# A change to a kernel

A Trainium2 kernel in Tile. Each change is traced through the code before it is run; then its result is given, and at the end why.

## The inputs

From the reference program:

~~~python
D_MODEL = 1024
BATCH = 1
SEQ = 2048
DEPTH = 1
DEC_BATCH = 8
DEC_SEQ = 1
PAST_LEN = 2048
PAGE_SIZE = 128
HEAD_DIM = 64
ATTN_HEADS = 8
ATTN_KV_HEADS = 2
WINDOW = 128
N_BUCKETS = 32
MAX_DISTANCE = 128
GLA_HEADS = 4
GLA_DK = 64
GLA_DV = 128
GLA_RANK = 16
GLA_TAU = 16.0
GLA_CHUNK = 64
ATTN_WIDTH = ATTN_HEADS * HEAD_DIM
GLA_WIDTH = GLA_HEADS * GLA_DV
MIX_WIDTH = ATTN_WIDTH + GLA_WIDTH
D_FF = -(-8 * D_MODEL // (3 * 256)) * 256
SPLIT_SIZES = (ATTN_WIDTH, ATTN_KV_HEADS * HEAD_DIM, ATTN_KV_HEADS * HEAD_DIM,
               GLA_HEADS * GLA_DK, GLA_HEADS * GLA_DK, GLA_WIDTH, GLA_WIDTH, GLA_RANK)
IN_WIDTH = sum(SPLIT_SIZES)
EPS = 1e-6
kernel_name = "hymba_swa_sink_gla_decode_step"
_drawn_inputs = setup_inputs
def setup_inputs(seed: int = 0) -> dict:
    key = jax.random.key(seed)
    ks = jax.random.split(key, 20)
    wb = min(WINDOW, PAST_LEN)
    def nrm(k, shape, scale):
        return scale * jax.random.normal(k, shape, jnp.float32)
    return {
        "x_prompt": nrm(ks[0], (BATCH, SEQ, D_MODEL), 1.0),
        "x_sample": nrm(ks[1], (DEC_BATCH, DEC_SEQ, D_MODEL), 1.0),
        "cache_k": nrm(ks[2], (DEPTH, DEC_BATCH, wb, ATTN_KV_HEADS, HEAD_DIM), 1.0),
        "cache_v": nrm(ks[3], (DEPTH, DEC_BATCH, wb, ATTN_KV_HEADS, HEAD_DIM), 1.0),
        "state_gla": nrm(ks[4], (DEPTH, DEC_BATCH, GLA_HEADS, GLA_DK, GLA_DV), 0.3),
        "attn_norm_g": 1.0 + nrm(ks[5], (DEPTH, D_MODEL), 0.1),
        "w_in": nrm(ks[6], (DEPTH, D_MODEL, IN_WIDTH), D_MODEL ** -0.5),
        "q_norm_g": 1.0 + nrm(ks[7], (DEPTH, HEAD_DIM), 0.1),
        "k_norm_g": 1.0 + nrm(ks[8], (DEPTH, HEAD_DIM), 0.1),
        "attn_sinks": nrm(ks[9], (DEPTH, ATTN_HEADS), 0.5),
        "rel_bias": nrm(ks[10], (N_BUCKETS, ATTN_HEADS), 0.5),
        "w_gla_gate2": nrm(ks[11], (DEPTH, GLA_RANK, GLA_HEADS * GLA_DK), GLA_RANK ** -0.5),
        "b_gla_gate": nrm(ks[12], (DEPTH, GLA_HEADS * GLA_DK), 0.1),
        "gla_norm_g": 1.0 + nrm(ks[13], (DEPTH, GLA_DV), 0.1),
        "w_o": nrm(ks[14], (DEPTH, MIX_WIDTH, D_MODEL), MIX_WIDTH ** -0.5),
        "ffn_norm_g": 1.0 + nrm(ks[15], (DEPTH, D_MODEL), 0.1),
        "w_gate": nrm(ks[16], (DEPTH, D_MODEL, D_FF), D_MODEL ** -0.5),
        "w_up": nrm(ks[17], (DEPTH, D_MODEL, D_FF), D_MODEL ** -0.5),
        "w_down": nrm(ks[18], (DEPTH, D_FF, D_MODEL), D_FF ** -0.5),
    }
def setup_inputs(seed=0):
    import zlib
    import numpy as np
    out = dict(_drawn_inputs(seed))
    spreads = {}
    factors = {'q_norm_g': 5.025, 'attn_sinks': 23.607}
    for name, (base, spread) in spreads.items():
        noise = np.random.default_rng([zlib.crc32(name.encode()), seed]).standard_normal(out[name].shape)
        drawn = base * np.exp(spread * noise) if base else spread * noise
        out[name] = jnp.asarray(drawn.astype(out[name].dtype))
    for name, factor in factors.items():
        out[name] = (out[name] * factor).astype(out[name].dtype)
    return out
~~~

## The kernel

This version passes the check below. Parts that the changes do not touch are left out, as marked.

~~~python
import math
from contextlib import ExitStack
import numpy as np
import concourse.bass as bass
import concourse.tile as tile
from concourse import mybir
from concourse.masks import make_identity
from concourse._compat import with_exitstack
F32 = mybir.dt.float32
F32R = mybir.dt.float32r
BF16 = mybir.dt.bfloat16
U8 = mybir.dt.uint8
# ... lines 13 to 15 left out
PSUM = bass.MemoryType.PSUM
DRAM = bass.MemoryType.DRAM
P = 128
D = 1024
KD = 8
NT = 2048
NB = NT // P
ND = 8
HD = 64
DFF = 2816
NF = DFF // P
IN_W = 2320
EPS = 1e-6
NEG = -1.0e30
# ... lines 30 to 37 stand in the diff
def hymba_kernel(ctx: ExitStack, tc: tile.TileContext, I, O, X=None, phases=3):
    nc = tc.nc
    X = X or {}
    def pool(stack, name, bufs, **kw):
        return stack.enter_context(tc.tile_pool(name=name, bufs=bufs, reuse_waits="tile", **kw))
    const = ctx.enter_context(tc.tile_pool(name="const", bufs=1))
    dram = ctx.enter_context(tc.tile_pool(name="dram", bufs=1, space=DRAM))
    small = ctx.enter_context(tc.tile_pool(name="small", bufs=6))
    ext_d = dram.tile([8, 384], F32, name="ext_d")
    nT_d = [dram.tile([P, 2, KD, 256], F32, name=f"nT_d{i}") for i in range(NB // 2)]
    mix_d = [dram.tile([P, 2, KD, P], F32, name=f"mix_d{i}") for i in range(NB)]
    lr_d = [dram.tile([16, 256], F32, name=f"lr_d{i}") for i in range(NB // 2)]
    vdec_d = dram.tile([ND, 512], F32, name="vdec_d")
    rdec_d = dram.tile([ND, 512], F32, name="rdec_d")
    r_d = [dram.tile([P, 512], F32, name=f"r_d{i}") for i in range(NB)]
    nc.scalar.preload_act_table_set("natural_log_exp_and_others")
    ident = const.tile([P, P], F32, name="ident")
    make_identity(nc, ident)
# ... lines 56 to 59 left out
    nTdec = const.tile([P, KD, 40], F32R, name="nTdec")
    mixdec = const.tile([P, KD, 40], F32R, name="mixdec")
    nc.gpsimd.memset(nTdec.bitcast(F32), 0.0)
    nc.gpsimd.memset(mixdec.bitcast(F32), 0.0)
    lrTdec = const.tile([16, ND], F32, name="lrTdec")
    w2 = const.tile([16, 256], F32, name="w2")
    gg = const.tile([P, 1], F32, name="gg")
    bT = const.tile([P, 2], F32, name="bT")
    nbT = const.tile([P, 2], F32, name="nbT")
    def split(h, l, src, eng=None):
        nc.scalar.copy(h, src)
        (eng or nc.vector).tensor_tensor(l, src, h.bitcast(F32), ALU.subtract)
    def fold(ps, w, pool):
        t = pool.tile([P, 512], F32, tag="rt", name="fold", bufs=1)[:ND]
# ... lines 74 to 83 stand in the diff
        nc.vector.tensor_scalar(v[:n, :cols], ss, scale, EPS, ALU.mult, ALU.add)
        nc.gpsimd.tensor_tensor(r[:n, :cols], v[:n, :cols], nhalf[:n, :cols], ALU.pow)
        return r[:n, :cols]
    def rstd_fast(ss, n, scale, cols):
        v = small.tile([P, 16], F32, tag="rf_v", name="rf_v")
        y = small.tile([P, 16], F32, tag="rf_y", name="rf_y")
        t = small.tile([P, 16], F32, tag="rf_t", name="rf_t")
        v, y, t = v[:n, :cols], y[:n, :cols], t[:n, :cols]
        nc.vector.tensor_scalar(v, ss, scale, EPS, ALU.mult, ALU.add)
        nc.scalar.activation(y, v, AF.Ln, scale=2.0 ** -44)
        nc.scalar.activation(y, y, AF.Exp, scale=-0.5, bias=lnb[:n])
        nc.vector.scalar_tensor_tensor(t, v, -0.5, y, ALU.mult, ALU.mult)
        nc.vector.tensor_tensor(t, t, y, ALU.mult)
        nc.vector.scalar_tensor_tensor(y, t, 1.5, y, ALU.add, ALU.mult)
        return y
    def norm_T(xt, n, gB, dst, junk, ps_pool, ps_tag, out=None):
        ss = small.tile([P, 1], F32, tag="ss", name="ss")
        nc.scalar.activation(junk, xt[:n].rearrange("p (k t) -> p k t", k=KD), AF.Square, accum_out=ss[:n])
        r = rstd(ss[:n], n, 1.0 / D)
        out = xt if out is None else out
        nc.vector.scalar_tensor_tensor(out[:n], xt[:n], r[:, 0:1], gB[:n], ALU.mult, ALU.mult)
        for hf in range(2):
            ps = ps_pool.tile([P, 512], F32, tag=ps_tag, name="ps_nT")
            for c in range(4):
                k = 4 * hf + c
                nc.tensor.transpose(ps[:, c * n:(c + 1) * n], out[:n, k * P:(k + 1) * P], ident[:n, :n])
            pv = ps[:, :4 * n].rearrange("p (c t) -> p c t", c=4)
            split(*dst(slice(4 * hf, 4 * hf + 4)), pv)
    with ExitStack() as ph:
        pc = pool(ph, "a_const", 1)
        sp = pool(ph, "a_s", 3)
        wl = pool(ph, "a_wl", 2)
# ... lines 116 to 118 left out
        wk = pool(ph, "a_wk", 2)
# ... lines 120 to 122 left out
        acc = pool(ph, "a_acc", 2, space=PSUM)
        trp = pool(ph, "a_tr", 2, space=PSUM)
        scp = pool(ph, "a_sc", 1, space=PSUM)
        ppp = pool(ph, "a_pp", 2, space=PSUM)
        aux = pool(ph, "a_aux", 1, space=PSUM)
# ... lines 128 to 138 left out
        def load_wq(k, nk):
            wr = stage().rearrange("p (k n) -> p k n", k=2)[:, :nk]
            nc.sync.dma_start(wr, w_in[:, k:k + nk, 0:512])
            split(WA[:, 0, k:k + nk, 0:512], WA[:, 1, k:k + nk, 0:512], wr)
        def load_wkv(k):
            wr = stage().rearrange("p (k n) -> p k n", k=4)
            nc.sync.dma_start(wr, w_in[:, k:k + 4, 512:768])
            split(WA[:, 0, k:k + 4, 512:768], WA[:, 1, k:k + 4, 512:768], wr)
        def load_lr():
            wr = sp.tile([P, KD, 16], F32, tag="S", name="wlr")
            nc.sync.dma_start(wr, w_in[:, :, 2304:2320])
            split(WA[:, 0, :, 768:784], WA[:, 1, :, 768:784], wr)
        def load_wr(k):
            wr = stage()
# ... lines 153 to 172 left out
            ps = acc.tile([P, 512], F32, tag="acc", name="ps_d")
# ... lines 174 to 178 left out
            ps = acc.tile([P, 512], F32, tag="acc", name="ps_dd")
# ... lines 180 to 222 left out
            nT = nTp.tile([P, 2, KD, P], F32R, tag="nT", name="nT")
# ... lines 224 to 233 left out
            ks = rp.tile([P, 272], F32, tag="ks", name="ks", bufs=2)
# ... lines 235 to 247 left out
            ps = trp.tile([P, 512], F32, tag="tr", name="ps_q")
# ... lines 249 to 256 left out
            ps = trp.tile([P, 512], F32, tag="tr", name="ps_k")
# ... lines 258 to 274 left out
        def attend(b):
# ... lines 276 to 283 left out
            S = []
# ... lines 285 to 316 left out
                po = aux.tile([P, 512], F32, tag="aux", name="po")
                for kt in kts:
                    ps = ppp.tile([P, 512], F32, tag="pp", name="ps_p")
# ... lines 320 to 331 left out
        def decode_a():
            with ExitStack() as decs:
# ... lines 334 to 348 left out
                pks = rp.tile([P, 272], F32, tag="ks", name="pks", bufs=2)
# ... lines 350 to 358 left out
                ps = aux.tile([P, 512], F32, tag="aux", name="ps_dq")
# ... lines 360 to 376 left out
                    ps = trp.tile([P, 512], F32, tag="tr", name="ps_dk")
# ... lines 378 to 391 left out
                ps = aux.tile([P, 512], F32, tag="aux", name="ps_sk")
# ... lines 393 to 396 left out
                ps = aux.tile([P, 512], F32, tag="aux", name="ps_dt")
# ... lines 398 to 408 left out
                ps = aux.tile([P, 512], F32, tag="aux", name="ps_dp")
# ... lines 410 to 413 left out
                ps = aux.tile([P, 512], F32, tag="aux", name="ps_do")
# ... lines 415 to 422 left out
                for v in range(2):
                    rows = slice(v * 64, (v + 1) * 64)
                    src = ps[rows, 0:64].rearrange("p (n h) -> p h n", h=8)[:, 4 * v:4 * v + 4, :]
                    split(mixdec[rows, 0:4, 0:ND], mixdec[rows, 0:4, 32:40], src)
        def make_bias():
            with tc.tile_pool(name="a_ext", bufs=1) as ep:
# ... lines 429 to 435 left out
                ps = aux.tile([P, 512], F32, tag="aux", name="ps_ext")
# ... lines 437 to 443 left out
                    ps = ppp.tile([P, 512], F32, tag="pp", name="ps_rev")
# ... lines 445 to 464 left out
        for b in range(NB):
            if b + 2 < NB:
                front(b + 2)
            if 1 < b + 1 < NB:
                project(b + 1)
                if b + 1 < NB - 2:
                    project_r(b + 1)
            attend(b)
            if b >= 1:
                next(dec, None)
            if b == 3:
                nc.sync.dma_start(gg, I["gla_norm_g"].rearrange("o d -> d o"))
                nc.sync.dma_start(w2, I["w_gla_gate2"][0])
                for p in range(2):
                    nc.sync.dma_start(bT[:, p:p + 1], I["b_gla_gate"][0:1, p * P:(p + 1) * P].rearrange("o d -> d o"))
                nc.gpsimd.tensor_scalar(nbT, bT, -1.0, None, ALU.mult)
                for nm_, cache in (("k_win_sample", "cache_k"), ("v_win_sample", "cache_v")):
                    nc.sync.dma_start(O[nm_][0, :, 0:P - 1].rearrange("n t h d -> n t (h d)"),
                                      I[cache][0, :, 1:P].rearrange("n t h d -> n t (h d)"))
        project_r(NB - 2)
# ... lines 485 to 494 stand in the diff
        v = wr.rearrange("p (k n) -> p k n", k=2)
        if k0 >= 4:
            return [(v, w_o[k0 * P:(k0 + 2) * P, cols].rearrange("(k p) n -> p k n", p=P))]
        return [(v[64 * h:64 * h + 64], w_o[h * 256 + k0 * 64:h * 256 + (k0 + 2) * 64, cols]
                 .rearrange("(k p) n -> p k n", p=64)) for h in range(2)]
    def add_h(h, n, dh, ps):
        hv = h[:n, dh * 512:(dh + 1) * 512]
        nc.vector.tensor_tensor(hv, ps[:n], hv, ALU.add)
        if n == ND:
# ... lines 504 to 510 stand in the diff
        wl = pool(ph, "b_wl", 2)
        dp = pool(ph, "b_dec", 1)
        lp = pool(ph, "b_lm", 1)
        gtp = pool(ph, "b_gt", 2)
# ... lines 515 to 520 stand in the diff
        acc = pool(ph, "b_acc", 2, space=PSUM)
        lvp = pool(ph, "b_lv", 2, space=PSUM)
        pop = pool(ph, "b_po", 1, space=PSUM)
        pstp = pool(ph, "b_pst", 1, space=PSUM)
        WV = wbv.tile([P, 2, KD, 512], F32R, name="WV")
        WQ1 = wq1.tile([P, 2 * KD * 256 + 128], F32R, name="WQ1")[:, 0:2 * KD * 256].rearrange("p (s k n) -> p s k n", s=2, k=KD // 2)
        W3 = wq0.tile([P, 2, KD // 2, 512], F32R, name="W3")
        def wq(i, k, nk=1):
            W = (W3, WQ1)[k // 4]
            return W[:, i, k % 4] if nk == 1 else W[:, i, k % 4:k % 4 + nk]
        def wv(i, k, nk=1):
            return WV[:, i, k] if nk == 1 else WV[:, i, k:k + nk]
        w_in = I["w_in"][0].rearrange("(k p) n -> p k n", p=P)
        def load_wv(k):
            wr = wraw.tile([P, 2, 512], F32, tag="wr", name="wrb")
            loads.append(nc.sync.dma_start(wr, w_in[:, k:k + 2, 1280:1792]))
            split(WV[:, 0, k:k + 2], WV[:, 1, k:k + 2], wr)
        loads = []
        with tc.tile_pool(name="b_stage", bufs=2, side="right", reuse_waits="tile") as stg:
            for k in range(KD):
                wr = stg.tile([P, 512], F32, tag="wr", name="wrq")
                loads.append(nc.sync.dma_start(wr, w_in[:, k, 768:1280]))
                split(wq(0, k), wq(1, k), wr)
        wraw = pool(ph, "b_wraw", 3, side="right")
# ... lines 545 to 572 left out
        def front_b(pp):
            W = 264 if pp == 0 else 256
            nT = zT[:, :, :, 0:264] if pp % 2 == 0 else zT[:, :, :, 264:520]
# ... lines 576 to 585 left out
            for o in range(4):
                ps = acc.tile([P, 512], F32, tag="acc", name="ps_qk")
                for k in range(KD):
                    cs = slice(o * P, (o + 1) * P)
# ... lines 590 to 597 left out
            def gates():
                la = gtp.tile([P, 528], F32, tag="la", name="la", bufs=1)
                t = gtp.tile([P, 528], F32, tag="Bt", name="Bt")
                def parts(x, p):
                    return [x[:, p * 256:(p + 1) * 256]] + ([x[:, 512 + p * ND:512 + (p + 1) * ND]] if pp == 0 else [])
                for p in range(2):
                    if p == 0 or pp == 0:
                        bank = acc.tile([P, 512], F32, tag="acc", name="ps_g")
# ... lines 606 to 622 left out
                    ps = acc.tile([P, 512], F32, tag="acc", name="ps_v")
# ... lines 624 to 650 left out
        def gla_b(pp):
# ... lines 652 to 693 left out
            ps = aux.tile([P, 512], F32, tag="aux", name="ps_d")
# ... lines 695 to 711 left out
            ps = aux.tile([P, 512], F32, tag="aux", name="ps_kd")
# ... lines 713 to 717 left out
            for c in range(2):
# ... lines 719 to 722 left out
                for p in range(2):
                    g = 2 * p + c
                    last = p == 1
# ... lines 726 to 747 left out
                ss = small.tile([P, 4], F32, tag="ss4", name="ss4")
# ... lines 749 to 756 left out
                ps = aux.tile([P, 512], F32, tag="aux", name="ps_m")
# ... lines 758 to 764 left out
        def decode_b():
# ... lines 766 to 778 left out
                    ps = aux.tile([P, 512], F32, tag="aux", name="ps_bo")
# ... lines 780 to 794 left out
            yield
            r = wl.tile([P, 512], F32, tag="r", name="rd", bufs=3)[:ND]
            nc.sync.dma_start(r, rdec_d)
            o2 = dp.tile([P, 32], F32, name="o2")
            nc.vector.tensor_tensor(o2, oT, oT, ALU.mult)
            ps = aux.tile([P, 512], F32, tag="aux", name="ps_b2")
            nc.tensor.matmul(ps[:, 0:32], ones, o2, start=True, stop=True)
            rr = rstd(ps[:, 0:32], P, 1.0 / P, 32)
            nc.vector.tensor_tensor(oT, oT, rr, ALU.mult)
            ps = aux.tile([P, 512], F32, tag="aux", name="ps_br")
            for hh in range(4):
                nc.tensor.transpose(ps[:, hh * ND:(hh + 1) * ND], r[:ND, hh * P:(hh + 1) * P], ident[:ND, :ND])
            mT = dp.tile([P, 4, ND], F32, name="mT")
# ... lines 808 to 852 stand in the diff
            gla_b(pp)
# ... lines 854 to 1031 stand in the diff
    n = np.maximum(dist, 0)
    nf = np.maximum(n, 1).astype(np.float32)
    large = 16 + (np.log(nf / 16) / np.float32(math.log(MAX_DISTANCE / 16)) * 16).astype(np.int32)
    bucket = np.where(n < 16, n, np.minimum(large, N_BUCKETS - 1))
    valid = (dist >= 0) & (dist < 128)
    t = np.zeros((33, 384), np.float32)
    t[bucket[valid], m[valid]] = 1.0
    t[32, ~valid] = NEG
    return t
def _lmask():
    s = np.arange(P)[:, None]
    cols = []
    for H in LEVELS:
        j = np.arange(64)[None, :] // H
        cols.append(((s // (2 * H)) == j) & ((s % (2 * H)) < H))
    return np.concatenate(cols, 1).astype(np.float32)
_INS = ["x_prompt", "x_sample", "cache_k", "cache_v", "state_gla", "attn_norm_g", "w_in", "q_norm_g", "k_norm_g",
        "attn_sinks", "rel_bias", "w_gla_gate2", "b_gla_gate", "gla_norm_g", "w_o", "ffn_norm_g", "w_gate", "w_up", "w_down"]
# ... lines 1050 to 1052 left out
def kernel(**inputs):
# ... lines 1054 to 1056 left out
    arrays, I, O = {}, {}, {}
    consts = {"c_onehot": _onehot(), "c_lmask": _lmask(), "c_flip": np.ascontiguousarray(np.eye(P, dtype=np.float32)[::-1])}
    for name in _INS + list(consts):
        a = np.ascontiguousarray(consts[name] if name in consts else inputs[name])
        arrays[f"in_{name}_dram"] = a
        I[name] = nc.dram_tensor(f"in_{name}_dram", a.shape, mybir.dt.from_np(a.dtype), kind="ExternalInput").ap()
    for name, shape in _OUTS:
        O[name] = nc.dram_tensor(f"out_{name}_dram", shape, F32, kind="ExternalOutput").ap()
# ... lines 1065 to 1068 left out
~~~

## The check

Each version is built for the chip and then run in the instruction-level simulator with its race detector on. The run must end, and the outputs must be finite and agree with the reference within bounds. A version can fail by a data race, a semaphore race, a deadlock, NaN or inf, wrong values, a read of memory that it has not written, or a refusal by the build. The simulator fills memory that was never written with NaN and refuses most reads of bytes that still belong to an earlier tile. Tile gives a tile its slot at its first write; tiles of one tag take their slots in the order in which the code first writes them, while other ready work may be reordered; a deadlock over slots is found when the kernel is built. The race detector takes semaphore waits and drains, with what follows from them, as order. Queue order serves between TensorE's matmuls and transposes, except in the row-tile case below; on another engine it does not order a compute instruction's write after an earlier compute instruction's read, whatever the distance. It also counts as data races, when nothing orders them, two engines on one PSUM bank and 32-partition quadrant, reads included; two matmuls from different row tiles of one tiling mode into one bank and quadrant; and two Pool instructions in which different Q7 cores both read or both write the same 16 partitions, the cores being counted from each operand's start partition. A wait on an engine's compute instruction covers its earlier compute instructions. Most reads of SBUF or PSUM bytes last written under another tensor's name are refused, padding included.

## Change 1, to the kernel above

~~~diff
--- before.py
+++ after.py
@@ -30,8 +30,11 @@
 N_BUCKETS = 32
 MAX_DISTANCE = 128
 LEVELS = (64, 32, 16, 8, 4, 2, 1)
-HALVES = ((0, 256), (256, 520))
-GROUPS = ((0, 8), (8, 16), (16, 22))
+NP = NF // 2
+GROUPS = ((0, 3), (3, 6), (6, 9), (9, 11))
+WIDTHS = (512, 516)
+PIECES = (((0, 512),), ((0, 258), (258, 516)))
+PRODS = ("P1", "P6", "P2", "P7", "P5", "P4", "P3")
 def bcast_rows(ap_1d, n, parts=P):
     return bass.AP(ap_1d.tensor, ap_1d.offset, [[0, parts], [1, n]])
 @with_exitstack
@@ -74,10 +77,10 @@
         nc.scalar.copy(t[:, :w], ps[32:40, :w])
         nc.vector.tensor_tensor(t[:, :w], ps[0:ND, :w], t[:, :w], ALU.add)
         return t
-    def mm3(ps, lh, ll, rh, rl, start, stop):
-        nc.tensor.matmul(ps, lh, rh, start=start, stop=False)
-        nc.tensor.matmul(ps, lh, rl, start=False, stop=False)
-        nc.tensor.matmul(ps, ll, rh, start=False, stop=stop)
+    def mm3(ps, lh, ll, rh, rl, start, stop, more=False):
+        nc.tensor.matmul(ps, lh, rh, start=start, stop=False, skip_group_check=more)
+        nc.tensor.matmul(ps, lh, rl, start=False, stop=False, skip_group_check=more)
+        nc.tensor.matmul(ps, ll, rh, start=False, stop=stop, skip_group_check=more)
     def rstd(ss, n, scale, cols=1):
         v = small.tile([P, 32], F32, tag="rs_v", name="rs_v")
         r = small.tile([P, 32], F32, tag="rs_r", name="rs_r")
@@ -485,10 +488,11 @@
         project_r(NB - 1)
     if phases < 2:
         return dict(mix=mix_d, nT=nT_d, mixdec=mixdec)
-    late = pool(ctx, "late", 1, side="right")
-    zT = late.tile([P, 2, KD, 520], F32R, name="zT")
-    h_d = [dram.tile([P, D], F32, name=f"h_d{i}") for i in range(4)]
+    h_d = [dram.tile([P, D], F32, name=f"h_d{i}") for i in range(NB)]
     hdec_d = dram.tile([ND, D], F32, name="hdec_d")
+    zc_d = [[dram.tile([P, 2, KD // 2, WIDTHS[sb]], F32, name=f"zc_d{sb}_{q}") for q in PRODS] for sb in range(2)]
+    md_d = [[dram.tile([P, 4, 7, p1 - p0, P], F32, name=f"md_d{sb}_{g}") for g, (p0, p1) in enumerate(GROUPS)]
+            for sb in range(2)]
     w_o = I["w_o"][0]
     def load_wo(wr, k0, dh):
         cols = slice(dh * 512, dh * 512 + 512)
@@ -504,7 +508,6 @@
             nc.vector.tensor_tensor(hv, ps[32:40], hv, ALU.add)
         return hv
     with ExitStack() as ph:
-        wsp = pool(ph, "b_ws", 1)
         pad = pool(ph, "b_pad", 1)
         pc = pool(ph, "b_const", 1)
         bdp = pool(ph, "b_bd", 1)
@@ -515,6 +518,7 @@
         wbv = pool(ph, "b_wv", 1)
         qkp = pool(ph, "b_qk", 2)
         wk = pool(ph, "b_wk", 2)
+        zT = pool(ph, "b_nT", 1, side="right").tile([P, 2, KD, 520], F32R, name="zT")
         wq1 = pool(ph, "b_wq1", 1, side="right")
         wq0 = pool(ph, "b_wq0", 1, side="right")
         aux = pool(ph, "b_aux", 2, space=PSUM)
@@ -808,45 +812,6 @@
             nc.vector.tensor_tensor(mT, oT.rearrange("p (n h) -> p h n", h=4), ps[:, 0:32].rearrange("p (h n) -> p h n", h=4), ALU.mult)
             nc.vector.tensor_scalar(mT, mT, gg, None, ALU.mult)
             split(mixdec[:, 4:8, 0:ND], mixdec[:, 4:8, 32:40], mT)
-        def mixer_out_0():
-            ws = wsp.tile([P, 4 * D], F32, name="ws")
-            gBf = ws[:, 0:D]
-            nc.sync.dma_start(gBf, bcast_rows(I["ffn_norm_g"], D))
-            for i in range(4):
-                nc.sync.dma_start(zT[:, :, :, i * P:(i + 1) * P].bitcast(F32), mix_d[i])
-            for dh, W in enumerate((wq, wv)):
-                for k0 in range(0, KD, 2):
-                    wr = wraw.tile([P, 2, 512], F32, tag="wr", name="wro")
-                    for dst, src in load_wo(wr.rearrange("p k n -> p (k n)"), k0, dh):
-                        nc.sync.dma_start(dst, src)
-                    split(W(0, k0, 2), W(1, k0, 2), wr)
-            def product(ti):
-                c0, n = ti * P, P if ti < 4 else ND
-                h = ws[:, (1 + ti % 3) * D:(2 + ti % 3) * D]
-                nc.sync.dma_start(h[:n], I["x_prompt"][0, c0:c0 + P, :] if ti < 4 else I["x_sample"].rearrange("n o d -> (n o) d"))
-                for dh, W in enumerate((wq, wv)):
-                    ps = acc.tile([P, 512], F32, tag="acc", name="ps_wo")
-                    for k in range(KD):
-                        if ti < 4:
-                            mm3(ps, zT[:, 0, k, c0:c0 + n], zT[:, 1, k, c0:c0 + n], W(0, k), W(1, k), k == 0, k == KD - 1)
-                        else:
-                            for hl in range(2):
-                                nc.tensor.matmul(ps[:40], mixdec[:, k], W(hl, k), start=k == 0 and hl == 0,
-                                                 stop=k == KD - 1 and hl == 1)
-                    add_h(h, n, dh, ps)
-                nc.sync.dma_start(h_d[ti] if ti < 4 else hdec_d, h[:n])
-                return h
-            def normalise(ti, h):
-                c0, n = ti * P, P if ti < 4 else ND
-                z = wraw.tile([P, D], F32, tag="wr", name="z0")
-                junk = zT[:, 0, :, c0:c0 + n] if ti < 4 else z[:n].rearrange("p (k t) -> p k t", k=KD)
-                norm_T(h, n, gBf, lambda ks: (zT[:, 0, ks, c0:c0 + n], zT[:, 1, ks, c0:c0 + n]), junk, aux, "aux", out=z)
-            hs = {}
-            for step, ti in (("p", 0), ("p", 1), ("n", 0), ("p", 2), ("n", 1), ("p", 3), ("n", 2), ("p", 4), ("n", 3), ("n", 4)):
-                if step == "p":
-                    hs[ti] = product(ti)
-                else:
-                    normalise(ti, hs[ti])
         front_b(0)
         dec = decode_b()
         for pp in range(NB // 2):
@@ -854,178 +819,337 @@
             next(dec, None)
             if pp + 1 < NB // 2:
                 front_b(pp + 1)
-        mixer_out_0()
         for p in range(2):
             for h in range(2):
                 nc.sync.dma_start(O["gla_state_prompt"][0, 0, 2 * p + h], Sbd[64 * h:64 * h + 64, p, h * P:(h + 1) * P])
-    if phases < 3:
-        return dict(mix=mix_d, nT=nT_d, mixdec=mixdec)
+    cu = pool(ctx, "c_units", 7)
+    craw = pool(ctx, "c_raw", 4)
+    csum = pool(ctx, "c_sums", 6)
+    mdec = pool(ctx, "c_mdec", 1).tile([P, NF, ND], F32, name="mdec")
+    w_g, w_u, w_d = (I[n][0] for n in ("w_gate", "w_up", "w_down"))
+    def sub(out, a, b):
+        nc.vector.tensor_tensor(out, a, b, ALU.subtract)
+    def add(out, a, b):
+        nc.vector.tensor_tensor(out, a, b, ALU.add)
     with ExitStack() as ph:
-        pc = pool(ph, "c_const", 1)
-        wk = pool(ph, "c_wk", 2)
-        wh_p = pool(ph, "c_whl", 4)
-        wr_p = pool(ph, "c_wraw", 4)
-        midp = pool(ph, "c_mid", 9)
-        mixp = pool(ph, "c_mix", 4)
-        hp = pool(ph, "c_h", 8, side="right")
-        acc = pool(ph, "c_acc", 4, space=PSUM)
-        gu = pool(ph, "c_gu", 4, space=PSUM)
-        gBf = pc.tile([P, D], F32, name="gBc")
-        nc.sync.dma_start(gBf, bcast_rows(I["ffn_norm_g"], D))
-        hdec = pc.tile([P, D], F32, name="hdec")
-        yTd = pc.tile([P, KD, ND], F32, name="yTd")
-        w_g, w_u, w_d = (I[n][0] for n in ("w_gate", "w_up", "w_down"))
-        def unit(loads, w=1024):
-            wr = wr_p.tile([P, 1024], F32, tag="wr", name="wrc")
-            for dst, src in loads(wr):
-                nc.sync.dma_start(dst, src)
-            hl = wh_p.tile([P, 2, 1024], F32R, tag="hl", name="hl")
-            split(hl[:, 0, :w], hl[:, 1, :w], wr[:, :w])
-            return hl
-        def unit_wo(k0, dh):
-            return unit(lambda wr: load_wo(wr, k0, dh))
-        def unit_ff(w, f):
-            return unit(lambda wr: [(wr.rearrange("p (k n) -> p k n", k=KD),
-                                     w[:, f * P:(f + 1) * P].rearrange("(k p) n -> p k n", p=P))])
-        def unit_wd(f0, dh):
-            cols = slice(dh * 512, dh * 512 + 512)
-            return unit(lambda wr: [(wr.rearrange("p (k n) -> p k n", k=2),
-                                     w_d[f0 * P:(f0 + 2) * P, cols].rearrange("(k p) n -> p k n", p=P))])
-        def unit_wdT(f0, nf, dq):
-            cols = slice(dq * 256, dq * 256 + 256)
-            return unit(lambda wr: [(wr[:, :nf * 256].rearrange("p (k n) -> p k n", k=nf),
-                                     w_d[f0 * P:(f0 + nf) * P, cols].rearrange("(k p) n -> p k n", p=P))], nf * 256)
-        def natural(units, nk, lhs, toks, evac):
-            pss = [acc.tile([P, 512], F32, tag="acc", name="ps_nat") for _ in toks]
-            for u in range(nk):
-                hl = units(u)
-                order = [(ti, j) for j in range(2) for ti in range(len(toks))]
-                if u == nk - 1:
-                    order = [(ti, j) for ti in range(len(toks)) for j in range(2)]
-                for ti, j in order:
-                    first, last = u == 0 and j == 0, u == nk - 1 and j == 1
-                    wh, wl = hl[:, 0, j * 512:(j + 1) * 512], hl[:, 1, j * 512:(j + 1) * 512]
-                    mm3(pss[ti], *lhs(ti, 2 * u + j), wh, wl, first, last)
-                    if u == nk - 1 and j == 1:
-                        evac(ti, pss[ti])
-        def mixer_out(sb):
-            toks = [(i * P, P) for i in range(4)]
-            mixs, hs = [], []
-            for i in range(4):
+        wop = pool(ph, "m_wo", 1, side="right")
+        zp = pool(ph, "m_z", 2, side="right")
+        mixp = pool(ph, "m_mix", 2, side="right")
+        hp = pool(ph, "m_h", 3, side="right")
+        bp = pool(ph, "m_b", 1, side="right")
+        tp = pool(ph, "m_t", 1, side="right")
+        hlp = pool(ph, "m_hl", 3, side="right")
+        acc = pool(ph, "m_acc", 4, space=PSUM)
+        trp = pool(ph, "m_tr", 3, space=PSUM)
+        WO = wop.tile([P, 2, KD, D], F32R, name="WO")
+        gBf = zp.tile([P, D], F32, name="gBf", bufs=1)
+        for dh in range(2):
+            for k0 in range(0, KD, 2):
+                wr = craw.tile([P, 1024], F32, tag="raw", name="wro")
+                for dst, src in load_wo(wr, k0, dh):
+                    nc.sync.dma_start(dst, src)
+                cols = slice(dh * 512, dh * 512 + 512)
+                split(WO[:, 0, k0:k0 + 2, cols], WO[:, 1, k0:k0 + 2, cols], wr.rearrange("p (k n) -> p k n", k=2))
+            if dh == 0:
+                nc.sync.dma_start(gBf, bcast_rows(I["ffn_norm_g"], D))
+        def product(ti):
+            n = P if ti < NB else ND
+            h = hp.tile([P, D], F32, tag="h", name="h")
+            if ti < NB:
                 mt = mixp.tile([P, 2, KD, P], F32R, tag="mix", name="mt")
-                nc.sync.dma_start(mt.bitcast(F32), mix_d[4 * sb + i])
-                mixs.append(mt)
-                ht = hp.tile([P, D], F32, tag="h", name="ht")
-                nc.sync.dma_start(ht, I["x_prompt"][0, (4 * sb + i) * P:(4 * sb + i + 1) * P, :])
-                hs.append(ht)
+                nc.sync.dma_start(mt.bitcast(F32), mix_d[ti])
+                nc.sync.dma_start(h, I["x_prompt"][0, ti * P:(ti + 1) * P, :])
+            else:
+                nc.sync.dma_start(h[:n], I["x_sample"].rearrange("n o d -> (n o) d"))
             for dh in range(2):
-                natural(lambda u, dh=dh: unit_wo(2 * u, dh), 4,
-                        lambda ti, k: (mixs[ti][:, 0, k], mixs[ti][:, 1, k]), toks,
-                        lambda ti, ps, dh=dh: add_h(hs[ti], toks[ti][1], dh, ps))
-            for ti, (c0, n) in enumerate(toks):
-                z = wk.tile([P, D], F32, tag="z", name="z", bufs=1)
-                junk = zT[:, 0, :, c0:c0 + n]
-                norm_T(hs[ti], n, gBf, lambda ks, c0=c0, n=n: (zT[:, 0, ks, c0:c0 + n], zT[:, 1, ks, c0:c0 + n]), junk, gu, "gu", out=z)
-            st[sb] = (toks, hs)
-        def gate_up(sb, gi):
-            halves = HALVES if sb == 0 else [(0, 512)]
-            mids = []
-            for f in range(*GROUPS[gi]):
-                wg = unit_ff(w_g, f)
-                wu = unit_ff(w_u, f)
-                mid = midp.tile([P, 2, 520], F32R, tag="mid", name="mid")
-                for c0, c1 in halves:
-                    w = c1 - c0
-                    pg = gu.tile([P, 512], F32, tag="gu", name="pg")
-                    pu = gu.tile([P, 512], F32, tag="gu", name="pu")
-                    for wt, ps in ((wg, pg), (wu, pu)):
-                        for k in range(KD):
-                            ks = slice(k * P, (k + 1) * P)
-                            mm3(ps[:, :w], wt[:, 0, ks], wt[:, 1, ks], zT[:, 0, k, c0:c1], zT[:, 1, k, c0:c1],
-                                k == 0, k == KD - 1)
-                    sg = wk.tile([P, 512], F32, tag="sg", name="sg")
-                    nc.scalar.activation(sg[:, :w], pg[:, :w], AF.Silu)
-                    nc.vector.tensor_tensor(sg[:, :w], sg[:, :w], pu[:, :w], ALU.mult)
-                    split(mid[:, 0, c0:c1], mid[:, 1, c0:c1], sg[:, :w])
-                mids.append(mid)
-                if sb == 1:
-                    next(fin, None)
-            return mids
-        def down(sb, gi, mids):
-            toks, hs = st[sb]
-            f0, f1 = GROUPS[gi]
-            for dh in range(2):
-                def evac_y(ti, ps, dh=dh):
-                    hv = add_h(hs[ti], P, dh, ps)
-                    if gi == len(GROUPS) - 1:
-                        t0 = (4 * sb + ti) * P
-                        nc.sync.dma_start(O["y_prompt"][0, t0:t0 + P, dh * 512:(dh + 1) * 512], hv)
-                natural(lambda u, dh=dh: unit_wd(f0 + 2 * u, dh), (f1 - f0) // 2,
-                        lambda ti, k: (mids[k][:, 0, ti * P:(ti + 1) * P], mids[k][:, 1, ti * P:(ti + 1) * P]), toks, evac_y)
-        def down_0(gi, mids):
-            f0, f1 = GROUPS[gi]
-            nf = f1 - f0
-            for dq in range(4):
-                banks = [(dd, c0, c1) for dd in range(2) for c0, c1 in HALVES]
-                pss = [acc.tile([P, 512], F32, tag="acc", name="ps_yT") for _ in banks]
-                for u in range(0, nf, 4):
-                    nu = min(4, nf - u)
-                    hl = unit_wdT(f0 + u, nu, dq)
-                    order = [(bi, j) for j in range(nu) for bi in range(4)]
-                    if u + nu == nf:
-                        order = [(bi, j) for bi in range(4) for j in range(nu)]
-                    for bi, j in order:
-                        dd, c0, c1 = banks[bi]
-                        cs = slice(j * 256 + dd * P, j * 256 + dd * P + P)
-                        mid = mids[u + j]
-                        mm3(pss[bi][:, :c1 - c0], hl[:, 0, cs], hl[:, 1, cs], mid[:, 0, c0:c1], mid[:, 1, c0:c1],
-                            u + j == 0, u + j == nf - 1)
-                for (dd, c0, c1), ps in zip(banks, pss):
-                    db = 2 * dq + dd
-                    parts = [(yTs[dq][:, dd * 512 + c0:dd * 512 + c0 + 256], ps[:, 0:256])]
-                    if c1 == 520:
-                        parts.append((yTd[:, db], ps[:, 256:264]))
-                    for y, p in parts:
-                        if gi == 0:
-                            nc.vector.tensor_copy(y, p)
-                        else:
-                            nc.vector.tensor_tensor(y, p, y, ALU.add)
-        def finish_0():
-            for ti in range(5):
-                n = P if ti < 4 else ND
-                if ti < 4:
-                    h = wr_p.tile([P, D], F32, tag="wr", name="hy")
-                    nc.sync.dma_start(h, h_d[ti])
-                    dst = O["y_prompt"][0, ti * P:(ti + 1) * P, :]
+                cols = slice(dh * 512, dh * 512 + 512)
+                ps = acc.tile([P, 512], F32, tag="acc", name="ps_wo")
+                for k in range(KD):
+                    if ti < NB:
+                        mm3(ps, mt[:, 0, k], mt[:, 1, k], WO[:, 0, k, cols], WO[:, 1, k, cols], k == 0, k == KD - 1)
+                    else:
+                        for hl in range(2):
+                            nc.tensor.matmul(ps[:40], mixdec[:, k], WO[:, hl, k, cols], start=k == 0 and hl == 0,
+                                             stop=k == KD - 1 and hl == 1)
+                add_h(h, n, dh, ps)
+            nc.sync.dma_start(h_d[ti] if ti < NB else hdec_d, h[:n])
+            return h
+        def normalise(ti, h, bs):
+            n = P if ti < NB else ND
+            z = zp.tile([P, D], F32, tag="z", name="z")
+            ss = small.tile([P, 1], F32, tag="ss", name="ss")
+            nc.scalar.activation(z[:n], h[:n], AF.Square, accum_out=ss[:n])
+            r = rstd(ss[:n], n, 1.0 / D)
+            nc.vector.scalar_tensor_tensor(z[:n], h[:n], r[:, 0:1], gBf[:n], ALU.mult, ALU.mult)
+            for hf in range(2):
+                ps = trp.tile([P, 512], F32, tag="tr", name="ps_zT")
+                for c in range(4):
+                    k = 4 * hf + c
+                    nc.tensor.transpose(ps[:, c * n:(c + 1) * n], z[:n, k * P:(k + 1) * P], ident[:n, :n])
+                pv = ps[:, :4 * n].rearrange("p (c t) -> p c t", c=4)
+                if n == P:
+                    (nc.scalar.copy if hf else nc.vector.tensor_copy)(bs[hf], pv)
                 else:
-                    h = hdec
-                    dst = O["y_sample"].rearrange("n o d -> (n o) d")
-                for dh in range(2):
-                    ps = acc.tile([P, 512], F32, tag="acc", name="ps_y")
-                    for c in range(4):
-                        db = 4 * dh + c
-                        src = yTs[db // 2][:, (db % 2) * 512 + ti * P:(db % 2) * 512 + ti * P + P] if ti < 4 else yTd[:, db]
-                        nc.tensor.transpose(ps[:n, c * P:(c + 1) * P], src, ident)
-                    hv = h[:n, dh * 512:(dh + 1) * 512]
-                    nc.vector.tensor_tensor(hv, ps[:n], hv, ALU.add)
-                nc.sync.dma_start(dst, h[:n])
-                yield
-        nc.sync.dma_start(hdec[:ND], hdec_d)
-        yTs = []
-        for _ in range(4):
-            yT = hp.tile([P, D], F32, tag="h", name="yT")
-            yTs.append(yT)
-        st = {}
-        fin = finish_0()
-        for sb in range(4):
-            for gi in range(len(GROUPS)):
-                mids = gate_up(sb, gi)
-                if gi == len(GROUPS) - 1 and sb < 3:
-                    mixer_out(sb + 1)
-                if sb == 0:
-                    down_0(gi, mids)
-                else:
-                    down(sb, gi, mids)
+                    for j in range(2):
+                        nc.vector.tensor_copy(bs[2 * j + hf], pv[:, :, 4 * j:4 * j + 4])
+        def operands(sb, mt, b):
+            w = 132 if (sb, mt) == (1, 3) else P
+            b11, b21, b12, b22 = (x[:, :, :w] for x in b)
+            t1, t2, t3, t4 = (tp.tile([P, 4, 132], F32, tag=f"t{i}", name=f"t{i}")[:, :, :w] for i in range(4))
+            sub(t1, b12, b11)
+            sub(t2, b22, t1)
+            sub(t3, b22, b12)
+            sub(t4, b21, t2)
+            for q, src in enumerate((b11, t2, b21, t3, t1, t4, b22)):
+                hl = hlp.tile([P, 2, 4, 132], F32R, tag="hl", name="zhl")
+                split(hl[:, 0, :, :w], hl[:, 1, :, :w], src)
+                nc.gpsimd.dma_start(zc_d[sb][q][:, :, :, mt * P:mt * P + w], hl[:, :, :, :w].bitcast(F32))
+        tiles = [8 * sb + 4 * j + mt for sb in range(2) for mt in range(4) for j in range(2)]
+        tiles.insert(len(tiles) - 2, NB)
+        hs, bs = {}, {}
+        def after(ti):
+            if ti == NB:
+                normalise(ti, hs.pop(ti), [x[:, :, P:P + 4] for x in bs[1, 3]])
+                return
+            sb, j, mt = ti // 8, (ti % 8) // 4, ti % 4
+            normalise(ti, hs.pop(ti), [x[:, :, :P] for x in bs[sb, mt][2 * j:2 * j + 2]])
+            if j == 1:
+                operands(sb, mt, bs.pop((sb, mt)))
+        for i, ti in enumerate(tiles):
+            if ti == NB or (ti % 8 < 4 and (ti // 8, ti % 4) not in bs):
+                key = (1, 3) if ti == NB else (ti // 8, ti % 4)
+                bs[key] = [bp.tile([P, 4, 132], F32, tag=f"b{q}", name=f"b{q}", bufs=2) for q in range(4)]
+            hs[ti] = product(ti)
+            if i:
+                after(tiles[i - 1])
+        after(tiles[-1])
+    cy = pool(ctx, "c_out", 2)
+    def units(parts, sums):
+        a11, a12, a21, a22 = parts
+        s = sums(a11, a12, a21, a22)
+        for q, src in zip(PRODS, s):
+            hl = cu.tile([P, 2, 512], F32R, tag="hl", name="whl")
+            hi, lo = hl[:, 0], hl[:, 1]
+            if len(src.shape) == 3:
+                hi, lo = (x.rearrange("p (k n) -> p k n", k=src.shape[1]) for x in (hi, lo))
+            split(hi, lo, src)
+            yield hl
+    def sums_a(a11, a12, a21, a22):
+        yield a11
+        x, y = (csum.tile([P, 512], F32, tag="s", name=n).rearrange("p (k n) -> p k n", k=4) for n in ("sx", "sy"))
+        sub(x, a11, a21)
+        sub(y, a22, x)
+        yield y
+        yield a12
+        yield x
+        add(x, a21, a22)
+        yield x
+        yield a22
+        sub(y, a12, y)
+        yield y
+    def sums_b(b11, b12, b21, b22):
+        yield b11
+        x, y = (csum.tile([P, 512], F32, tag="s", name=n) for n in ("tx", "ty"))
+        sub(x, b22, b12)
+        add(y, x, b11)
+        yield y
+        yield b21
+        yield x
+        sub(x, b12, b11)
+        yield x
+        sub(y, b21, y)
+        yield y
+        yield b22
+    BANK = {"P1": "a", "P2": "a", "P6": "b", "P7": "b", "P4": "b", "P5": "c", "P3": "c"}
+    class Strassen:
+        def __init__(self, ppool, width, pieces, tag, done):
+            self.pp, self.pieces, self.done = ppool, pieces, done
+            self.p1, self.u2, self.u3 = (cy.tile([P, 516], F32, tag=tag + x, name=tag + x) for x in ("p1", "u2", "u3"))
+            self.banks = {}
+        def bank(self, q, i):
+            key = BANK[q], i
+            if q in ("P1", "P6", "P5"):
+                self.banks[key] = self.pp.tile([P, 512], F32, tag=BANK[q], name="ps_" + BANK[q])
+            return self.banks[key]
+        def ready(self, q, i):
+            c0, c1 = self.pieces[i]
+            ps = self.banks[BANK[q], i][:, :c1 - c0]
+            p1, u2, u3 = (x[:, c0:c1] for x in (self.p1, self.u2, self.u3))
+            if q == "P1":
+                nc.scalar.copy(p1, ps)
+            elif q == "P6":
+                add(u2, ps, p1)
+            elif q == "P7":
+                add(u3, ps, p1)
+            elif q == "P5":
+                add(u3, ps, u3)
+                self.done("22", i, u3)
+            elif q == "P4":
+                add(p1, ps, p1)
+                self.done("21", i, p1)
+            elif q == "P3":
+                add(u2, ps, u2)
+                self.done("12", i, u2)
+            elif q == "P2":
+                self.done("11", i, ps)
+    with ExitStack() as ph:
+        zcp = pool(ph, "g_zc", 1, side="right")
+        pa = pool(ph, "g_ps", 3, space=PSUM)
+        class Ps:
+            def tile(self, shape, dt, tag, name):
+                return pa.tile(shape, dt, tag=tag, name=name, bufs={"a": 3, "b": 3, "c": 2}[tag])
+        def load_w(w, fp):
+            raws = []
+            for kh in range(2):
+                wr = craw.tile([P, 1024], F32, tag="raw", name="wrg").rearrange("p (k n) -> p k n", k=4)
+                nc.sync.dma_start(wr, w[kh * 512:(kh + 1) * 512, fp * 256:(fp + 1) * 256].rearrange("(k p) n -> p k n", p=P))
+                raws.append(wr)
+            r0, r1 = raws
+            return units((r0[:, :, 0:P], r1[:, :, 0:P], r0[:, :, P:], r1[:, :, P:]), sums_a)
+        def pair(sb, fp, zc):
+            W, pieces = WIDTHS[sb], PIECES[sb]
+            m11 = cy.tile([P, 516], F32, tag="m11", name="m11")
+            def gate_done(which, i, c):
+                c0, c1 = pieces[i]
+                out = m11[:, c0:c1] if which == "11" else c
+                nc.scalar.activation(out, c, AF.Silu)
+            sg = Strassen(Ps(), W, pieces, "g", gate_done)
+            su = None
+            def up_done(which, i, c):
+                c0, c1 = pieces[i]
+                m = {"11": m11, "22": sg.u3, "21": sg.p1, "12": sg.u2}[which][:, c0:c1]
+                nc.vector.tensor_tensor(m, c, m, ALU.mult)
+            su = Strassen(Ps(), W, pieces, "u", up_done)
+            def prod(st, q, hl):
+                z = zc[q]
+                hv = hl.rearrange("p s (k n) -> p s k n", k=4)
+                for i, (c0, c1) in enumerate(pieces):
+                    ps = st.bank(q, i)[:, :c1 - c0]
+                    for k in range(4):
+                        mm3(ps, hv[:, 0, k], hv[:, 1, k], z[:, 0, k, c0:c1], z[:, 1, k, c0:c1],
+                            q in ("P1", "P6", "P5") and k == 0, k == 3, q not in ("P1", "P6", "P5"))
+                    st.ready(q, i)
+            ug, uu = load_w(w_g, fp), load_w(w_u, fp)
+            if len(pieces) == 1:
+                for q in PRODS:
+                    prod(sg, q, next(ug))
+                    prod(su, q, next(uu))
+            else:
+                for st, us in ((sg, ug), (su, uu)):
+                    for q in PRODS:
+                        prod(st, q, next(us))
+            m21, m12, m22 = (x[:, :W] for x in (sg.p1, sg.u2, sg.u3))
+            mm = m11[:, :W]
+            if sb == 1:
+                for f, j, m in ((0, 0, mm), (0, 1, m12), (1, 0, m21), (1, 1, m22)):
+                    nc.scalar.copy(mdec[:, 2 * fp + f, 4 * j:4 * j + 4], m[:, 512:516])
+            s1, s2, s3 = (x[:, :512] for x in (su.p1, su.u2, su.u3))
+            m11_, m21, m12, m22 = (x[:, :512] for x in (m11, sg.p1, sg.u2, sg.u3))
+            add(s1, m12, m22)
+            sub(s2, s1, m11_)
+            sub(s3, m11_, m12)
+            sub(m12, m21, s2)
+            g = next(g for g, (p0, p1) in enumerate(GROUPS) if p0 <= fp < p1)
+            for q, src in enumerate((m11_, s2, m21, s3, s1, m22, m12)):
+                nc.gpsimd.dma_start(md_d[sb][g][:, :, q, fp - GROUPS[g][0], :], src.rearrange("p (m t) -> p m t", m=4))
+        for sb in range(2):
+            zc = {}
+            for q, name in enumerate(PRODS):
+                zc[name] = zcp.tile([P, 2, 4, 516], F32R, tag=f"z{q}", name=f"z{q}")[:, :, :, :WIDTHS[sb]]
+                nc.sync.dma_start(zc[name].bitcast(F32), zc_d[sb][q])
+            for fp in range(NP):
+                pair(sb, fp, zc)
+    with ExitStack() as ph:
+        wdp = pool(ph, "d_w", 22, side="right")
+        mrp = pool(ph, "d_mr", 2, side="right")
+        dcp = pool(ph, "d_dec", 1)
+        pa = pool(ph, "d_ps", 3, space=PSUM)
+        class Pd:
+            def tile(self, shape, dt, tag, name):
+                return pa.tile(shape, dt, tag=tag, name=name, bufs={"a": 3, "b": 3, "c": 2}[tag])
+        mhl = dcp.tile([P, NF, 40], F32R, name="mhl")
+        nc.gpsimd.memset(mhl.bitcast(F32), 0.0)
+        split(mhl[:, :, 0:ND], mhl[:, :, 32:40], mdec)
+        def group(g):
+            p0, p1 = GROUPS[g]
+            npr = p1 - p0
+            last = g == len(GROUPS) - 1
+            us = []
+            for p in range(p0, p1):
+                raws = []
+                for f in range(2):
+                    wr = craw.tile([P, 1024], F32, tag="raw", name="wrd")
+                    nc.sync.dma_start(wr, w_d[(2 * p + f) * P:(2 * p + f + 1) * P, :])
+                    raws.append(wr)
+                r0, r1 = raws
+                uq = {}
+                b = (r0[:, 0:512], r0[:, 512:], r1[:, 0:512], r1[:, 512:])
+                for q, src in zip(PRODS, sums_b(*b)):
+                    hl = wdp.tile([P, 2, 512], F32R, tag="w", name="dhl")
+                    split(hl[:, 0], hl[:, 1], src)
+                    uq[q] = hl
+                us.append(uq)
+            def decode():
+                def dmm(ps, f, q, start):
+                    for pi in range(npr):
+                        for hl in range(2):
+                            nc.tensor.matmul(ps[:40], mhl[:, 2 * (p0 + pi) + f], us[pi][q][:, hl],
+                                             start=start and pi == 0 and hl == 0, stop=pi == npr - 1 and hl == 1, skip_group_check=not start)
+                y0, y1 = (cy.tile([P, 516], F32, tag=t, name="ydec")[:ND, :512] for t in ("up1", "uu2"))
+                hi, lo = slice(0, ND), slice(32, 40)
+                pa_ = Pd().tile([P, 512], F32, "a", "ps_ea")
+                dmm(pa_, 0, "P1", True)
+                nc.scalar.copy(y1, pa_[hi])
+                add(y1, pa_[lo], y1)
+                dmm(pa_, 1, "P2", False)
+                pc_ = Pd().tile([P, 512], F32, "c", "ps_ec")
+                dmm(pc_, 0, "P5", True)
+                dmm(pc_, 1, "P3", False)
+                nc.scalar.copy(y0, pa_[hi])
+                add(y0, pa_[lo], y0)
+                add(y1, pc_[hi], y1)
+                add(y1, pc_[lo], y1)
+                for dh, y in enumerate((y0, y1)):
+                    nc.gpsimd.dma_start(hdec_d[:, dh * 512:(dh + 1) * 512], y, accum_op=ALU.add)
+            for mi in range(8):
+                sb, mt = mi // 4, mi % 4
+                t0 = 8 * sb + mt
+                mr = mrp.tile([P, 7, 384], F32, tag="mr", name="mr")[:, :, :npr * P]
+                nc.sync.dma_start(mr, md_d[sb][g][:, mt].rearrange("p q r t -> p q (r t)"))
+                c11 = cy.tile([P, 516], F32, tag="m11", name="c11")[:, :512]
+                hq = {}
+                if last:
+                    for which in ("11", "22", "21", "12"):
+                        ti, dh = t0 + 4 * (which[0] == "2"), int(which[1] == "2")
+                        hq[which] = cy.tile([P, 516], F32, tag={"11": "up1", "22": "uu2", "21": "uu3", "12": "m11"}[which], name="hq")[:, :512]
+                        nc.sync.dma_start(hq[which], h_d[ti][:, dh * 512:(dh + 1) * 512])
+                def done(which, i, c):
+                    ti, dh = t0 + 4 * (which[0] == "2"), int(which[1] == "2")
+                    cols = slice(dh * 512, dh * 512 + 512)
+                    if last:
+                        add(hq[which], c, hq[which])
+                        nc.gpsimd.dma_start(O["y_prompt"][0, ti * P:(ti + 1) * P, cols], hq[which])
+                        return
+                    if which == "11":
+                        nc.scalar.copy(c11, c)
+                        c = c11
+                    nc.gpsimd.dma_start(h_d[ti][:, cols], c, accum_op=ALU.add)
+                st = Strassen(Pd(), 512, ((0, 512),), "g", done)
+                for q, name in enumerate(PRODS):
+                    hl = cu.tile([P, 2, 512], F32R, tag="hl", name="mhl_")
+                    split(hl[:, 0, :npr * P], hl[:, 1, :npr * P], mr[:, q])
+                    ps = st.bank(name, 0)
+                    for pi in range(npr):
+                        cs = slice(pi * P, (pi + 1) * P)
+                        w = us[pi][name]
+                        mm3(ps, hl[:, 0, cs], hl[:, 1, cs], w[:, 0], w[:, 1],
+                            name in ("P1", "P6", "P5") and pi == 0, pi == npr - 1, name not in ("P1", "P6", "P5"))
+                    st.ready(name, 0)
+                if mi == 0:
+                    decode()
+        for g in range(len(GROUPS)):
+            group(g)
+        nc.sync.dma_start(O["y_sample"].rearrange("n o d -> (n o) d"), hdec_d)
 def _onehot():
     m = np.arange(384)
     dist = 255 - m
~~~

### Trace

1. The diff, in order.
- Constants: `HALVES` goes. `NP=11`, pair groups 3+3+3+2, `WIDTHS=(512,516)`, `PIECES`, and the order `P1,P6,P2,P7,P5,P4,P3` arrive.
- `mm3` gains `more`, passed as `skip_group_check`.
- `late` and its zT go. `h_d` grows to 16, and DRAM tiles `zc_d` and `md_d` appear.
- Phase b loses `wsp` and `mixer_out_0`, and gets its own right-side zT.
- Left pools `c_units` 7, `c_raw` 4, `c_sums` 6 and `mdec` are opened.
- New m phase: products, norms, operand sums to `zc_d`.
- `units`, `sums_a`, `sums_b` and `Strassen`, with PSUM tags a, b, c.
- g phase: gate and up into `md_d`. d phase: down, with accumulating DMAs into `h_d` and `hdec_d`.

2. Is the removed zT still needed outside phase b? `front_b` uses it inside the same `with`, and the new tile is made before it. The later phases read `zc_d`. The removed `wsp` has only `mixer_out_0` as a printed user. Lines 545 to 572 and others are left out.

3. Space, m phase, bytes per partition. Right: WO 2·8·1024·4 = 65536; gBf 4096 + z 8192; mix 16384; h 12288; b 4·2·2112 = 16896; t 8448; hl 3·4224 = 12672. Sum 144512. Left: 28672 + 16384 + 12288 + 704 = 58048. Together 202560. The g phase: 7·16512 = 115584, `cy` 7·2·2080 = 29120 (2064 padded to a multiple of 32), plus 58048 = 202752. The d phase: 90112 + 21504 + 29120 + 3520 + 58048 = 202304. The Trainium skill (SBUF) gives about 208 KiB usable, leaving about 10,000 in the g phase. Printed const: ident 512, nTdec and mixdec 1280 each, w2 1024, a few small ones. `small` with 6 slots: 768 + 768 + 3·384, plus ss, ss4 and seven more small tags at 192 each, 4416. With nhalf and lnb the sum is near 8.8 KB. It fits by about 1.3 KB; lines 56 to 59 and others are left out, so the margin is not exact.

4. PSUM: m uses 4 + 3 = 7 banks. g and d use a 3, b 3, c 2 = 8, exactly the limit. With one piece, sg and su hold 2 a, 2 b, 2 c. With two pieces, sg runs fully before su, so again 2, 2, 2. No slot is needed that only a later instruction frees.

5. m order. `tiles` starts 0,4,1,5 and ends 10,14,16,11,15. At ti=0 bs[0,0] is made; at 4 `after(0)` fills b0,b1; at 1 bs[0,1] is made, then `after(4)` fills b2,b3 and runs `operands(0,0)`. Two slots per b tag suffice. At 16 the key (1,3) is made, then `after(14)`. At 11 the key exists, and `after(16)` writes columns 128 to 131 of all four. `after(11)` and `after(15)` fill the rest, then `operands(1,3)` with w=132.
Are columns 128:132 read unwritten anywhere? Elsewhere w=128, and `zc_d[1]` columns 384:516 are covered by mt=3. All written.

6. Operand algebra. bs index is 2j+hf, so b is (b11,b21,b12,b22), as unpacked. t1=b12-b11, t2=b22-t1, t3=b22-b12, t4=b21-t2. The stored order b11,t2,b21,t3,t1,t4,b22 matches P1,P6,P2,P7,P5,P4,P3, with P4's sign folded in.
`sums_a`: x=a11-a21 (S3), y=a22-x (S2), then a12, S3, x=a21+a22 (S1), a22, y=a12-S2 (S4). It matches. In `load_w`, r0 is the first contraction half and r1 the second, so a12=r1[:,:,0:P] meets b21.

7. Accumulation in banks. P1 starts a and is copied to p1; P2 adds without start: a=P1+P2=C11. P6 starts b, u2=P1+P6; P7 adds, so u3=P6+P7+P1; P4 adds, p1=P1+P6+P7+P4=C21. P5 starts c, u3+P5=C22; P3 adds, u2+P5+P3=C12. Does any start clear a neighbour's bits? The Trainium skill (PSUM) says first_mm clears its own bank only, and each tile owns a bank. A matmul after a read of its bank is a tracked same-tile dependency, so there is no collision.

8. In-place silu: is an operand spoiled before its last use? u3 is silued at P5 and not read later; p1 at P4, after P7 read it; u2 at P3, last. `up_done` maps 22,21,12 to u3,p1,u2. sg's call precedes su's in both branches.

9. Mid sums. A11=m11, A12=m21, A21=m12, A22=m22 for tokens × features. s1=m12+m22, s2=s1-m11, s3=m11-m12, and last m12:=m21-s2. s1 and s3 have read m12 first. DMA order m11,s2,m21,s3,s1,m22,m12 fits PRODS. mdec takes columns 512:516 at sb=1 for fp 0 to 10: all 22×8 values.

10. Units pipeline. `csum`: two generators hold x,y each, 4 of 6 slots. `c_raw`: four loads per pair, reused after the sums. In fp=1 the loads wait for fp=0's reads, already traced. `zip` draws seven items, matching seven `next` calls.

11. Down. `sums_b`: b11; x=b22-b12; y=x+b11; b21; x; x=b12-b11; y=b21-y; b22. Correct. `d_w`: 3·7=21 tiles in 22 slots; group 1's later tiles wait for group 0's matmuls, all earlier. First trip g=0, mi=0: md_d[0][0][:,0] is [P,7,384], t0=0. Last g=3, mi=7: npr=2, width 256, t0=11, tiles 11 and 15. Each `md_d` region was written for its fp offset by the g phase; no hole.

12. Accumulating DMA. Two accumulates on one h_d region in flight would lose data, as the Trainium skill (DMA) warns. Groups 0 to 2 each touch a given slice of the named DRAM tile once, and dependencies on that tile put a completion wait between them. They come from gpsimd, fp32 to fp32, as needed. The last group's load of h_d follows the same tracking.

13. `decode`: a=m0·b11, copied into y1, then m1·b21 makes y0. c=m0·(b12-b11)+m1·b22, added to y1. Right. Rows 0:8 and 32:40 are both added; mhl is zeroed elsewhere. Tags up1 and uu2 have 2 slots, one hq and one y in group 3. `c11` stays unwritten in group 3 and so takes no slot before hq["12"].

14. Operands: every add has one PSUM input, and gpsimd only sees SBUF or DRAM. Source partitions 32:40 of PSUM beside SBUF at 0 are not two SBUF inputs, so the quadrant rule is not met. Matmul width 258 is one bank.

15. Precision: one Winograd level on three-term split products adds a few roundings of fp32 size. Nothing printed amplifies that much.

16. Weighing: no fault found. The riskiest access is the repeated accumulate on `h_d[ti][:, cols]`, closed by h_d being a tracked DRAM tile with one accumulate per slice per group. The residual risk is the narrow space margin with hidden constants. The forecast is a pass.

Verdict before the run: it passes the check (chance of passing: 83 in 100).

### Result

The version passed the check. It also gave the right result on a Trainium2 chip.

## Why change 1 passed

A near version deadlocked:

~~~text
DeadlockException: Deadlock detected!
Tile wrg_10453 (needed by I-10454, InstDMACopy from kernel.py::1011) is waiting for a slot of tag 'raw' of pool 'c_raw' (bufs=4); all of that tag's slots are held by wrg_10175, wrg_10177, wrg_10179, wrg_10181.
Tile s3_10291 (needed by I-10292, InstTensorTensor from kernel.py::831) is waiting for a slot of tag 's' of pool 'c_sums' (bufs=4); all of that tag's slots are held by s1_10217, s1_10238, s2_10218, s2_10239.
Tile z0_13226 (needed by I-13227, InstDMACopy from kernel.py::1065) is waiting for a slot of tag 'z0' (without tag= or offset=, a tile's tag is its name) of pool 'g_zc' (bufs=1); all of that tag's slots are held by z0_10154.
[cut]
~~~

From that version to this one (the hunks that bear on the fault; 6 others are left out):

~~~diff
--- before.py
+++ after.py
@@ -825,5 +825,5 @@
     cu = pool(ctx, "c_units", 7)
     craw = pool(ctx, "c_raw", 4)
-    csum = pool(ctx, "c_sums", 4)
+    csum = pool(ctx, "c_sums", 6)
     mdec = pool(ctx, "c_mdec", 1).tile([P, NF, ND], F32, name="mdec")
     w_g, w_u, w_d = (I[n][0] for n in ("w_gate", "w_up", "w_down"))
@@ -937,33 +937,27 @@
     def sums_a(a11, a12, a21, a22):
         yield a11
-        s1 = csum.tile([P, 512], F32, tag="s", name="s1").rearrange("p (k n) -> p k n", k=4)
-        s2 = csum.tile([P, 512], F32, tag="s", name="s2").rearrange("p (k n) -> p k n", k=4)
-        add(s1, a21, a22)
-        sub(s2, s1, a11)
-        yield s2
+        x, y = (csum.tile([P, 512], F32, tag="s", name=n).rearrange("p (k n) -> p k n", k=4) for n in ("sx", "sy"))
+        sub(x, a11, a21)
+        sub(y, a22, x)
+        yield y
         yield a12
-        s3 = csum.tile([P, 512], F32, tag="s", name="s3").rearrange("p (k n) -> p k n", k=4)
-        sub(s3, a11, a21)
-        yield s3
-        yield s1
+        yield x
+        add(x, a21, a22)
+        yield x
         yield a22
-        s4 = csum.tile([P, 512], F32, tag="s", name="s4").rearrange("p (k n) -> p k n", k=4)
-        sub(s4, a12, s2)
-        yield s4
+        sub(y, a12, y)
+        yield y
     def sums_b(b11, b12, b21, b22):
         yield b11
-        t1 = csum.tile([P, 512], F32, tag="s", name="t1")
-        t2 = csum.tile([P, 512], F32, tag="s", name="t2")
-        sub(t1, b12, b11)
-        sub(t2, b22, t1)
-        yield t2
+        x, y = (csum.tile([P, 512], F32, tag="s", name=n) for n in ("tx", "ty"))
+        sub(x, b22, b12)
+        add(y, x, b11)
+        yield y
         yield b21
-        t3 = csum.tile([P, 512], F32, tag="s", name="t3")
-        sub(t3, b22, b12)
-        yield t3
-        yield t1
-        t4 = csum.tile([P, 512], F32, tag="s", name="t4")
-        sub(t4, b21, t2)
-        yield t4
+        yield x
+        sub(x, b12, b11)
+        yield x
+        sub(y, b21, y)
+        yield y
         yield b22
     BANK = {"P1": "a", "P2": "a", "P6": "b", "P7": "b", "P4": "b", "P5": "c", "P3": "c"}
~~~

The easiest place to break was the slot budget of tag `s` in `c_sums`. For sb=0, `prod(sg, q, next(ug))` and `prod(su, q, next(uu))` alternate, so two `sums_a` generators are open at once.

In the near version each made `s1` and `s2` and kept both: `s1` was yielded only after `s3`, and `s2` was still to be read by `sub(s4, a12, s2)`. Two generators filled all four slots. The message shows this: `s3_10291` waits while s1_10217, s1_10238, s2_10218 and s2_10239 hold them. The four `raw` tiles are still to be read by the stuck generators, so `wrg_10453` waits. `z0_13226`, the second `z0`, likely waits behind the same stall.

The passing version makes only `x, y` per generator and forms S3, then S1, in x, and S2, then S4, in y. `add(x, a21, a22)` is issued after the split that read S3, and Tile orders that rewrite. Four tiles are live, and `csum = pool(ctx, "c_sums", 6)` leaves two more.

The rule comes from the message: a tile waits when every slot of its tag is held. The code shows that the releasing reads come later. The larger pool alone, with the old sums, was not run. The chip result is the stated run of this version; the near version gave no program.

The trace in hindsight. The forecast was right. Step 10 decided it: "two generators hold x,y each, 4 of 6 slots" is the correct count, though step 16 ranked the accumulate on `h_d` as the riskiest access instead.

Step 14 is false in "every add has one PSUM input": `add(x, a21, a22)`, `add(y, x, b11)` and `add(s1, m12, m22)` have no PSUM input and two SBUF inputs. These start on the same partition, so nothing breaks.

The space sums recount correctly: 202560, 202752 and 202304. Step 3's margin rested on left-out lines, 56 to 59 among them, and the build settles that it fits. Step 4's slot claim and step 15's precision claim were asserted rather than worked out; the passing run settles both for these inputs.

To carry over. When generators that allocate temporaries from one tag are advanced in turn, add up the tiles each still has to read at every yield, and check that the next allocation finds a slot not held by a read that comes later.
